# A change to a kernel

A Trainium2 kernel in raw Bass. Each change is traced through the code before it is run; then its result is given, and at the end why.

## The inputs

From the reference program:

~~~python
D_MODEL = 1024
BATCH = 1
SEQ = 512
DEPTH = 2
N_BRANCH = 4
BRANCH_WIDTH = D_MODEL // 2
POOL_WINDOWS = (2, 4, 8, 16)
POOL_GROUPS = len(POOL_WINDOWS)
POOL_GROUP_DIM = BRANCH_WIDTH // POOL_GROUPS
HGRN_HEAD_DIM = 128
HGRN_HEADS = BRANCH_WIDTH // HGRN_HEAD_DIM
HGRN_CHUNK = 64
GMLP_CHUNK = 128
GMLP_GROUPS = 4
GMLP_GROUP_DIM = BRANCH_WIDTH // GMLP_GROUPS
FOX_HEAD_DIM = 128
FOX_HEADS = BRANCH_WIDTH // FOX_HEAD_DIM
FOX_BLOCK = 128
N_IN = BRANCH_WIDTH * (1 + 4 + 2 + 3) + FOX_HEADS
PEER_HEADS = 8
PEER_N_KEYS = 128
PEER_N_EXPERTS = PEER_N_KEYS * PEER_N_KEYS
PEER_TOPK = 16
PEER_QUERY_DIM = 256
PEER_HALF = PEER_QUERY_DIM // 2
PEER_BLOCK = 128
ALPHA = (2.0 * DEPTH) ** 0.25
BETA = (8.0 * DEPTH) ** -0.25
LN_EPS = 1e-5
RMS_EPS = 1e-6
NEG_BIG = -1e30
kernel_name = "hybrid_pool_hgrn2_gmlp_fox_peer_deepnorm"
_drawn_inputs = setup_inputs
def setup_inputs(seed: int = 0) -> dict:
    key = jax.random.key(seed)
    ks = jax.random.split(key, 24)
    f32 = jnp.float32
    L, D, W = DEPTH, D_MODEL, BRANCH_WIDTH
    def nrm(k, shape, scale):
        return jax.random.normal(k, shape, f32) * scale
    return {
        "x": nrm(ks[0], (BATCH, SEQ, D), 1.0),
        "w_in": nrm(ks[1], (L, D, N_IN), D ** -0.5),
        "b_fox_f": nrm(ks[2], (L, FOX_HEADS), 0.1),
        "pool_w": nrm(ks[3], (L, POOL_GROUPS, POOL_GROUP_DIM, POOL_GROUP_DIM), POOL_GROUP_DIM ** -0.5),
        "pool_scale": 1.0 + nrm(ks[4], (L, W), 0.02),
        "hgrn_lb_logits": nrm(ks[5], (L, W), 0.1),
        "hgrn_norm_g": 1.0 + nrm(ks[6], (L, HGRN_HEAD_DIM), 0.02),
        "gmlp_ln_g": 1.0 + nrm(ks[7], (L, W), 0.02),
        "gmlp_ln_b": nrm(ks[8], (L, W), 0.02),
        "gmlp_ws": nrm(ks[9], (L, GMLP_GROUPS, GMLP_CHUNK, GMLP_CHUNK), 0.02),
        "gmlp_bs": 1.0 + nrm(ks[10], (L, GMLP_GROUPS, GMLP_CHUNK), 0.01),
        "w_gate": nrm(ks[11], (L, D, N_BRANCH * D), D ** -0.5),
        "b_gate": nrm(ks[12], (L, N_BRANCH * D), 0.02),
        "w_branch": nrm(ks[13], (L, N_BRANCH, W, D), BETA * W ** -0.5),
        "w_out": nrm(ks[14], (L, D, D), BETA * D ** -0.5),
        "ln1_g": 1.0 + nrm(ks[15], (L, D), 0.02),
        "ln1_b": nrm(ks[16], (L, D), 0.02),
        "peer_wq": nrm(ks[17], (L, D, PEER_HEADS * PEER_QUERY_DIM), D ** -0.5),
        "peer_keys": nrm(ks[18], (L, 2, PEER_HEADS, PEER_N_KEYS, PEER_HALF), PEER_HALF ** -0.5),
        "peer_u": nrm(ks[19], (L, PEER_N_EXPERTS, D), D ** -0.5),
        "peer_v": nrm(ks[20], (L, PEER_N_EXPERTS, D), BETA),
        "ln2_g": 1.0 + nrm(ks[21], (L, D), 0.02),
        "ln2_b": nrm(ks[22], (L, D), 0.02),
    }
def setup_inputs(seed=0):
    import zlib
    import numpy as np
    out = dict(_drawn_inputs(seed))
    spreads = {}
    factors = {'b_fox_f': 3.092,
     'pool_scale': 3.573,
     'hgrn_lb_logits': 8.0,
     'hgrn_norm_g': 4.133,
     'gmlp_ln_g': 29.332,
     'gmlp_ln_b': 29.96,
     'gmlp_bs': 14.59,
     'b_gate': 4.354}
    for name, (base, spread) in spreads.items():
        noise = np.random.default_rng([zlib.crc32(name.encode()), seed]).standard_normal(out[name].shape)
        drawn = base * np.exp(spread * noise) if base else spread * noise
        out[name] = __import__('jax').numpy.asarray(drawn.astype(out[name].dtype))
    for name, factor in factors.items():
        out[name] = (out[name] * factor).astype(out[name].dtype)
    return out
~~~

## The kernel

This version passes the check below. Parts that the changes do not touch are left out, as marked.

~~~python
import math
from contextlib import ExitStack
import concourse.bass as bass
from concourse import mybir
F32 = mybir.dt.float32
F32R = mybir.dt.float32r
U32 = mybir.dt.uint32
U16 = mybir.dt.uint16
ALU = mybir.AluOpType
ACT = mybir.ActivationFunctionType
AX = mybir.AxisListType.X
ds = bass.ds
P = 128
D_MODEL = 1024
SEQ = 512
DEPTH = 2
KT = D_MODEL // P
NT = SEQ // P
W = D_MODEL // 2
WT = W // P
# ... lines 21 to 58 left out
def make_link(eng, sem, start=0):
# ... lines 60 to 66 left out
def as_f32(v):
    return v.bitcast(F32)
def matmul_split(nc, out, lhsT, rhs, first, last):
    (lh, ll), (rh, rl) = lhsT, rhs
    nc.tensor.matmul(out, lh, rl, start=first, stop=False)
    nc.tensor.matmul(out, lh, rh, start=False, stop=False)
    return nc.tensor.matmul(out, ll, rh, start=False, stop=last)
# ... lines 74 to 77 left out
def build_program(nc, a):
    with ExitStack() as whole:
# ... lines 80 to 91 left out
        sem = Signals()
        layers_seen = {}
        def sb(ctx, name, shape, dt=F32, side="left"):
            n = layers_seen[name] = layers_seen.get(name, -1) + 1
            return ctx.enter_context(nc.sbuf_tensor(f"{name}_{n}" if n else name, shape, dt, side=side))
        bank = [whole.enter_context(nc.psum_tensor(f"bank{i}", [P, 512], F32)) for i in range(8)]
# ... lines 98 to 102 left out
        xh = sb(whole, "xT_high", [P, KT, SEQ], F32R)
        xl = sb(whole, "xT_low", [P, KT, SEQ], F32R)
        ident = sb(whole, "ident", [P, P])
# ... lines 106 to 180 left out
        fmax, fsum = (sb(whole, n, [P, 16], side="right") for n in ("fmax", "fsum"))
# ... lines 182 to 185 left out
        class Norm:
# ... lines 187 to 194 left out
            def tokens(self, t):
                return self.x_near[:, t - 1, :] if t else x_far[:]
            def normalize(self, dve, link, t, add, before=lambda half: None):
# ... lines 198 to 208 left out
                V.tensor_scalar(self.std[:, t:t + 1], self.mv[:, t, 1:2], LN_EPS, None, ALU.add).then_inc(s["var_ready"], 1)
                if t == self.rows_at[0]:
                    dve.wait_ge(s["rows_in"], self.rows_at[1])
                link(V.scalar_tensor_tensor(out=rt, in0=tok, scalar=self.mv[:, t, 0:1], in1=self.g_row,
                                            op0=ALU.subtract, op1=ALU.mult))
                dve.wait_ge(s["std_ready"], t + 1)
                link(V.reciprocal(self.rstd[:, t:t + 1], self.std[:, t:t + 1]))
                V.scalar_tensor_tensor(out=tok, in0=rt, scalar=self.rstd[:, t:t + 1], in1=self.b_row,
                                       op0=ALU.mult, op1=ALU.add).then_inc(s["x_ready"], 1)
# ... lines 218 to 220 left out
            def turn(self, t):
                for half in range(2):
                    for q in range(4):
                        k = 4 * half + q
                        tr = nc.tensor.transpose(bank[2 * t + half][:, q * P:(q + 1) * P],
                                                 self.tokens(t)[:, k * P:(k + 1) * P], ident[:])
                    tr.then_inc(self.s["turned"], 1)
            def high(self, act, t):
                for half in range(2):
                    act.wait_ge(self.s["turned"], 2 * t + half + 1)
                    nc.scalar.activation(xh[:, 4 * half:4 * half + 4, t * P:(t + 1) * P],
                                         bank[2 * t + half][:].rearrange("p (q n) -> p q n", q=4), ACT.Copy).then_inc(self.s["high_done"], 1)
            def low(self, dve, t):
                for half in range(2):
                    part = (slice(None), slice(4 * half, 4 * half + 4), slice(t * P, (t + 1) * P))
                    dve.wait_ge(self.s["high_done"], 2 * t + half + 1)
                    nc.vector.tensor_tensor(xl[part], bank[2 * t + half][:].rearrange("p (q n) -> p q n", q=4), as_f32(xh[part]),
                                            ALU.subtract).then_inc(self.s["low_done"], 1)
# ... lines 239 to 245 stand in the diff
                raw = first_block[0].rearrange("p (r k n) -> p r k n", r=2, n=512)
# ... lines 247 to 262 stand in the diff
                    return 2 * n_T + b if j == 0 else 2 * n_T + 2 + b
                with nc.Block() as block:
                    @block.sync
                    def _(sp):
                        def load(j, b):
                            for r in range(2):
                                if 2 * j + b:
                                    sp.wait_ge(w_low, 4 * j + 2 * b + r - 1)
                                sp.dma_start(raw[:, r], a["w_in"][layer, block_of(j, b)][:, 4 * r:4 * r + 4, :]).then_inc(loaded[r], 16)
                        def store(t):
                            if layer:
                                sp.wait_ge(s["x_ready"], t + 1)
                                sp.dma_start(a["x_res"][:, t], norm.tokens(t)).then_inc(s["x_out"], 16)
                        if layer:
                            sp.dma_start(norm.g_row, a["ln2_g"][layer - 1].partition_broadcast(P)).then_inc(s["rows_in"], 16)
                            sp.dma_start(norm.b_row, a["ln2_b"][layer - 1].partition_broadcast(P)).then_inc(s["rows_in"], 16)
                            for t in range(1, NT):
                                sp.dma_start(norm.tokens(t), a["x_mid"][:, t - 1]).then_inc(x_in[t], 16)
                        else:
                            for t in range(NT):
                                sp.dma_start(norm.tokens(t), a["x"].rearrange("o (t p) d -> p (o t) d", p=P)[:, t]).then_inc(x_in[t], 16)
                                if t == 0:
                                    load(0, 0)
# ... lines 286 to 292 stand in the diff
                        store(2)
                        store(3)
                        for r in range(2):
                            sp.wait_ge(w_low, 5 + r)
                            sp.dma_start(raw[:, r], a["w_in"][layer, 1][:, 4 * r:4 * r + 4, :]).then_inc(loaded[r], 16)
                        with sp.Fori(0, n_T - 1) as i:
                            for b in range(2):
                                for r in range(2):
                                    sp.wait_ge(w_low, 4 * i + 2 * b + r + 7)
                                    sp.dma_start(raw[:, r], a["w_in"][layer, 2 * i + b + 2][:, 4 * r:4 * r + 4, :]).then_inc(loaded[r], 16)
                        for b in range(2):
                            load(n_pairs - 1, b)
# ... lines 305 to 310 stand in the diff
                        def turn(t):
                            if layer:
                                pe.wait_ge(s["x_ready"], t + 1)
                            else:
                                if t == 0:
# ... lines 316 to 318 left out
                        def first(t, b):
                            tok = slice(t * P, (t + 1) * P)
                            for k in range(KT):
                                if k % 4 == 0:
                                    pe.wait_ge(s["low_done"], 2 * t + (2 if b else k // 4 + 1))
                                    pe.wait_ge(w_low, 2 * b + k // 4 + 1)
# ... lines 325 to 335 stand in the diff
                                            pe.wait_ge(w_low, 4 * j + 2 * b + k // 4 + 1)
                                        x2 = (xh[:, k, cols], xl[:, k, cols]) if token_major else (xh[:, k, :], xl[:, k, :])
                                        w2 = ((wh[b][:, k, :], wl[b][:, k, :]) if token_major else
                                              (wh[b][:, k, cols], wl[b][:, k, cols]))
                                        lhsT, rhs = (x2, w2) if token_major else (w2, x2)
                                        mm = matmul_split(nc, bank[n][:], lhsT, rhs, k == 0, k == KT - 1)
                                    mm.then_inc(mm_done, 1)
# ... lines 343 to 347 left out
                                first(t, 1)
                            if t + 1 < NT:
                                turn(t + 1)
                            if layer == 0 or t:
                                first(t, 1)
# ... lines 353 to 364 stand in the diff
                    def pairs_after_first(eng, split, copy, scaled, parity):
                        def out(j, b, dst, first, copy=copy):
                            for n in range(4 * b + parity, 4 * b + 4, 2):
                                eng.wait_ge(mm_done, 8 * j + n + 1)
                                copy(dst[:, 2 * (j - first) + n // 4, n % 4, :], bank[n][:]).then_inc(kept[parity], 1)
                        if layer:
                            eng.wait_ge(s["x_out"], 16 * NT)
                        with eng.Fori(1, n_T) as j:
                            out(j, 0, projT, 1)
                            split(j + 1, 0)
                            out(j, 1, projT, 1)
                            split(j + 1, 1)
                        out(n_T, 0, projT, 1)
                        split(n_pairs - 1, 0)
                        out(n_T, 1, projT, 1, scaled)
                        split(n_pairs - 1, 1)
                        for b in range(2):
                            out(n_pairs - 1, b, projN, n_pairs - 2)
                    @block.scalar
                    def _(act):
                        def copy(o, i):
                            return nc.scalar.activation(o, i, ACT.Copy)
                        def scaled(o, i):
                            return nc.scalar.activation(o, i, ACT.Copy, scale=FOX_SCALE)
                        def high(j, b):
                            if isinstance(j, int) and j == 1:
                                act.wait_ge(mm_done, 7 + b)
                            elif not isinstance(j, int) or j:
                                act.wait_ge(mm_done, 8 * j + 4 * b - 4)
                            for r in range(2):
                                act.wait_ge(loaded[r], 32 * j + 16 * b + 16)
                                nc.scalar.activation(wh[b][:, 4 * r:4 * r + 4, :], raw[:, r], ACT.Copy).then_inc(w_high, 1)
# ... lines 397 to 404 left out
                                norm.high(act, t)
                            if t:
                                keep_first(act, copy, 0, t - 1)
                        high(1, 0)
                        keep_first(act, copy, 0, NT - 1)
# ... lines 410 to 418 stand in the diff
                    @block.vector
                    def _(dve):
                        link = make_link(dve, s["chain"])
                        def copy(o, i):
                            return nc.vector.tensor_copy(o, i)
                        def scaled(o, i):
                            return nc.vector.tensor_scalar(o, i, FOX_SCALE, None, ALU.mult)
                        def low(j, b):
                            for r in range(2):
                                dve.wait_ge(w_high, 4 * j + 2 * b + r + 1)
                                nc.vector.tensor_tensor(wl[b][:, 4 * r:4 * r + 4, :], raw[:, r], as_f32(wh[b][:, 4 * r:4 * r + 4, :]),
                                                        ALU.subtract).then_inc(w_low, 1)
                        for t in range(NT):
                            if layer and t:
                                dve.wait_ge(x_in[t], 16)
                                norm.normalize(dve, link, t, add=True)
# ... lines 435 to 439 left out
                                norm.low(dve, t)
                            if t:
                                keep_first(dve, copy, 1, t - 1)
                        low(1, 0)
                        keep_first(dve, copy, 1, NT - 1)
# ... lines 445 to 456 stand in the diff
                        if layer == 0:
                            constants(nc, pool, None, None, once, lbl, lb_work, lb_exp)
                        else:
                            pool.dma_reset()
                            peer_before.clear(pool)
        def query_stage(layer, merged, early, keys, mixed, qT, load_next, raw, wo_in):
            with ExitStack() as ctx:
                wh = sb(ctx, "qs_wh", [P, KT * D_MODEL], F32R)
                wl = sb(ctx, "qs_wl", [P, KT * D_MODEL], F32R)
                wo_raw, wo_h, wo_l = (v[:].rearrange("p (k n) -> p k n", n=D_MODEL) for v in (raw, wh, wl))
# ... lines 467 to 470 left out
                norm = Norm(ctx, "qs", early[:, 0:DT, :], early[:, DT:DT + 2, :], *rows)
                s, pj = norm.s, project_sems()
                loaded, w_high, w_low, mm_done, kept = (pj[n] for n in ("loaded", "w_high", "w_low", "mm_done", "kept"))
# ... lines 474 to 477 left out
                with nc.Block() as block:
                    @block.sync
                    def _(sp):
# ... lines 481 to 484 left out
                        sp.dma_start(early[:, 0:DT, :], x_dram[:, 1:]).then_inc(x_in, 16)
                        sp.dma_start(norm.g_row, a["ln1_g"][layer].partition_broadcast(P)).then_inc(s["rows_in"], 16)
                        sp.dma_start(norm.b_row, a["ln1_b"][layer].partition_broadcast(P)).then_inc(s["rows_in"], 16)
# ... lines 488 to 494 left out
                        def store(t):
                            sp.wait_ge(s["x_ready"], t + 1)
                            sp.dma_start(a["x_mid"][:, t - 1], norm.tokens(t)).then_inc(s["x_out"], 16)
# ... lines 498 to 507 left out
                    def _(pe):
# ... lines 509 to 532 left out
                        def half_tokens(n, part):
# ... lines 534 to 540 left out
                            if part:
                                mm.then_inc(mm_done, 1)
# ... lines 543 to 558 left out
                        for n in range(8):
                            b, cols = n // 4, slice(n % 4 * P, (n % 4 + 1) * P)
                            pe.wait_ge(kept[n % 2], n // 2 + 1)
# ... lines 562 to 566 left out
                            mm.then_inc(mm_done, 1)
                    def keep(eng, copy, i, b, parity):
                        for n in range(4 * b + parity, 4 * b + 4, 2):
                            eng.wait_ge(mm_done, 8 * i + n + 1)
                            copy(qT[:, 2 * i + b, n % 4, :], bank[n][:]).then_inc(kept[parity], 1)
                    @block.scalar
                    def _(act):
                        def copy(o, i):
                            return nc.scalar.activation(o, i, ACT.Copy)
                        def high(i, b):
                            if i:
                                act.wait_ge(mm_done, 4 * b + 4)
# ... lines 579 to 582 left out
                            for r in range(2):
                                act.wait_ge(loaded[r], 32 * i + 16 * b + 16)
                                nc.scalar.activation(wq_h[:, b, 4 * r:4 * r + 4, :], wq_raw[:, r], ACT.Copy).then_inc(w_high, 1)
                        nc.scalar.activation(mh[:, 0, :], merged[:, 0, :], ACT.Copy).then_inc(wo_high, 1)
                        for k in range(1, KT):
                            nc.scalar.activation(mh[:, k, :], merged[:, k, :], ACT.Copy)
                            act.wait_ge(wo_in[k // 2], 16)
                            nc.scalar.activation(wo_h[:, k, :], wo_raw[:, k % 4, :], ACT.Copy).then_inc(wo_high, 1)
# ... lines 591 to 606 left out
                    def _(dve):
# ... lines 608 to 610 left out
                        def low(i, b, parts=range(2)):
                            for r in parts:
                                dve.wait_ge(w_high, 4 * i + 2 * b + r + 1)
                                nc.vector.tensor_tensor(wq_l[:, b, 4 * r:4 * r + 4, :], wq_raw[:, r], as_f32(wq_h[:, b, 4 * r:4 * r + 4, :]),
                                                        ALU.subtract).then_inc(w_low, 1)
# ... lines 616 to 622 left out
                        for k in range(KT):
                            dve.wait_ge(wo_high, k + 1)
                            nc.vector.tensor_tensor(ml[:, k, :], merged[:, k, :], as_f32(mh[:, k, :]), ALU.subtract).then_inc(mixed_low, 1)
                            if k == 0:
                                dve.wait_ge(wo_first, 1)
                            nc.vector.tensor_tensor(wo_l[:, k, :], wo_raw[:, k % 4, :], as_f32(wo_h[:, k, :]),
                                                    ALU.subtract).then_inc(wo_low, 1)
# ... lines 630 to 645 left out
        peer = None
        kept = ExitStack()
        first_block = [sb(kept, "first_raw", [P, KT * 512], side="right")[:], sb(kept, "first_high", [P, KT * 512], F32R, side="right")[:],
                       sb(kept, "first_low", [P, KT * 512], F32R, side="right")[:]]
        for layer in range(DEPTH):
            with ExitStack() as upper:
                with ExitStack() as mix:
                    projT = sb(mix, "projT", [P, 6, 4, SEQ])
                    mixing = Signals()
                    with ExitStack() as ctx:
# ... lines 656 to 669 stand in the diff
                        merging = ([sem(f"mg_loaded{b}") for b in range(2)], *(sem(f"mg_{n}") for n in ("w_high", "w_low", "br_high")))
                        first_w, first_branch = mixer_stage(nc, a, layer, sb, mixing, merging, gate0, bank, (xh, xl), x_far, projT, projN, ffT, ident, ident_r, lvl_mask, neg_mask, head_sel,
                                    pool_rc, scan_keep, one_minus_lb, minus_rest, fmax, fsum)
                    kept = ExitStack()
                    merged = sb(kept, "merged", [P, KT, SEQ], side="right")
                    ur = merged[:].rearrange("p k n -> p (k n)").rearrange("p (c k n) -> p c k n", c=EC, k=KT)
                    projecting = ExitStack()
                    w_raw = sb(projecting, "w_raw", [P, 4 * D_MODEL], side="right")
# ... lines 678 to 683 left out
                    merge_stage(nc, a, layer, sb, sem, bank, projT, xh, xl, x_far, first_w, first_branch, merged, w_raw, wo_in, clear_entered)
                    mixing.release()
                peer = Signals()
                def first_u(stage, group):
                    def load(sp, r):
                        half = slice(EC // 2 * r, EC // 2 * (r + 1))
                        sp.dma_start(ur[:, half], a["peer_u"][layer, group, :, half]).then_inc(peer(f"{stage}_u_in{r}"), 16)
                    return load
                far = Far(nc, a, layer, sb, peer, upper, x_far)
                with ExitStack() as ffn:
# ... lines 694 to 696 left out
                    with ExitStack() as ctx:
# ... lines 698 to 702 left out
                        def load_next(sp):
                            sp.dma_start(keys[:], a["peer_keys"][layer]).then_inc(peer("rt_keys_in"), 16)
# ... lines 705 to 714 left out
                first_block = [merged[:].rearrange("p k n -> p (k n)"), *(v[:].rearrange("p c k n -> p (c k n)") for v in (uh, ul))]
# ... lines 716 to 718 left out
                experts_stage(nc, a, layer, sb, peer, bank, xh, xl, u, far, storing, sem, closing_norm, first_block, project_sems())
        kept.close()
def merge_stage(nc, a, layer, sb, sem, bank, projT, xh, xl, spare, first_w, first_branch, merged, wo_raw, wo_in, clear_entered):
    KW = KT + WT
    with ExitStack() as ctx:
# ... lines 724 to 776 left out
        with nc.Block() as block:
# ... lines 778 to 855 left out
            def _(act):
                act.sem_inc(gated, 2)
                def split_branch(m, parts=None):
# ... lines 859 to 862 left out
                    for part in parts or [slice(0, WT)]:
                        nc.scalar.activation(brh[:, m % 2, part], projT[:, m, part], ACT.Copy).then_inc(br_high, 1)
                def high(n, b):
# ... lines 866 to 870 left out
                    nc.scalar.activation(wh[:, b, needed(n)], raw_of(n, b), ACT.Copy).then_inc(w_high, 1)
                split_branch(0, [slice(k, k + 1) for k in range(2, WT)])
                nc.scalar.activation(projT[:, T_FQ, WT - 1, :], bank[7][:], ACT.Copy).then_inc(last_head, 1)
# ... lines 874 to 898 left out
            def _(dve):
# ... lines 900 to 903 left out
                def split_branch(m, k=None):
                    if m == 2:
                        dve.wait_ge(br_high, WT + 2 + k)
                        V.tensor_tensor(brl[:, 0, k], projT[:, 2, k], as_f32(brh[:, 0, k]), ALU.subtract).then_inc(br_low, 1)
                        return
                    if m:
# ... lines 910 to 912 left out
                        V.tensor_tensor(brl[:, m % 2], projT[:, m], as_f32(brh[:, m % 2]), ALU.subtract).then_inc(br_low, 1)
                        return
                    for k in range(WT):
                        dve.wait_ge(br_high, k + 1)
                        V.tensor_tensor(brl[:, 0, k], projT[:, 0, k], as_f32(high_of(0, k)), ALU.subtract).then_inc(br_low, 1)
                def low(n, b):
                    dve.wait_ge(w_high, n + 1)
                    V.tensor_tensor(wl[:, b, needed(n)], raw_of(n, b), as_f32(wh[:, b, needed(n)]),
                                    ALU.subtract).then_inc(w_low, 1)
                split_branch(0)
                for m in range(4):
                    if m in (0, 2):
                        split_branch(m + 1)
                    def products(n, dt, b, last=False):
# ... lines 927 to 932 left out
                        else:
                            V.tensor_tensor(prod[:, b, :], gate[:, b, :], bank[2 + b][:], ALU.mult).then_inc(prods, 1)
                            dve.wait_ge(prods, n + 3)
                            V.tensor_tensor(merged[:, ds(dt, 1), :], merged[:, ds(dt, 1), :], prod[:, b:b + 1, :], ALU.add).then_inc(added, 1)
# ... lines 937 to 948 left out
class HiddenAhead:
    def __init__(self, nc, a, layer, ctx, sb, sem, bank, x, u, load_next, stage, first, groups, next_stage):
        self.nc, self.a, self.layer, self.bank, self.x, self.first = nc, a, layer, bank, x, first
        self.ur, self.uh, self.ul = u
        self.load_next, self.groups = load_next, groups
# ... lines 954 to 987 left out
    def high(self, act, n, c):
        act.wait_ge(self.u_in[c // (EC // 2)], 16 * n + 16)
        act.wait_ge(self.h_mm, EC * n + c + 1)
        self.nc.scalar.activation(self.uh[:, c], self.ur[:, c], ACT.Copy).then_inc(self.u_high, 1)
    def low(self, eng, n, c):
        eng.wait_ge(self.u_high, EC * n + c + 1)
        eng.tensor_tensor(self.ul[:, c], self.ur[:, c], as_f32(self.uh[:, c]), ALU.subtract).then_inc(self.u_low, 1)
    def multiply(self, pe, n, c, part=slice(0, KT)):
        xh, xl = self.x
# ... lines 997 to 1004 left out
    def high_for_next(self, act, c):
        act.wait_ge(self.next_in, 16)
        act.wait_ge(self.h_mm, EC * self.groups + c + 1)
        self.nc.scalar.activation(self.uh[:, c], self.ur[:, c], ACT.Copy).then_inc(self.next_high, 1)
    def low_for_next(self, eng, c):
        eng.wait_ge(self.next_high, c + 1)
        eng.tensor_tensor(self.ul[:, c], self.ur[:, c], as_f32(self.uh[:, c]), ALU.subtract).then_inc(self.next_low, 1)
    def multiply_for_next(self, pe, c):
        xh, xl = self.x
# ... lines 1014 to 1023 left out
class Far:
# ... lines 1025 to 1030 left out
        self.dots = sb(ctx, "far_dots", [P, PAIRS])
# ... lines 1032 to 1044 left out
    def dot(self, dve, m):
        dve.wait_ge(self.landed[m % RING], 16 * (m // RING) + 16)
        row = self.rows[:, m % RING, :]
        self.nc.vector.tensor_tensor_reduce(out=row, in0=row, in1=self.x[:], scale=1.0, scalar=0.0, op0=ALU.mult, op1=ALU.add,
                                            accum_out=self.dots[:, m:m + 1]).then_inc(self.used, 1)
    def activate(self, act):
        act.wait_ge(self.used, PAIRS)
        self.nc.scalar.activation(self.dots[:], self.dots[:], ACT.Gelu_apprx_tanh).then_inc(self.acted, 1)
    def weigh(self, dve):
# ... lines 1054 to 1057 left out
        V.tensor_tensor(self.dots[:], self.dots[:], self.gate[:], ALU.mult).then_inc(self.weighed, 1)
        dve.wait_ge(self.weighed, 1)
    def add(self, dve, m):
        dve.wait_ge(self.landed[m % RING], 16 * (m // RING) + 16)
        dve.wait_ge(self.used, m)
        self.nc.vector.scalar_tensor_tensor(out=self.x[:], in0=self.rows[:, m % RING, :], scalar=self.dots[:, m - PAIRS:m - PAIRS + 1],
                                            in1=self.x[:], op0=ALU.mult, op1=ALU.add).then_inc(self.used, 1)
def route_stage(nc, a, layer, sb, sem, bank, qT, keys, x, u, load_next, ident, iota_row, rowT, colT, gateT, far):
    H, K = PEER_HEADS, TOPK
    with ExitStack() as ctx:
# ... lines 1068 to 1080 left out
        row, col = found[:, 0, 0, :], found[:, 1, 0, :]
# ... lines 1082 to 1093 left out
        ahead = HiddenAhead(nc, a, layer, ctx, sb, sem, bank, x, u, load_next, "rt", 0, AHEAD_ROUTE, "sp")
# ... lines 1095 to 1284 left out
def spread_stage(nc, a, layer, sb, sem, bank, x, u, load_next, iota_row, rowT, colT, gateT):
    STEP = 16
    with ExitStack() as ctx:
        ahead = HiddenAhead(nc, a, layer, ctx, sb, sem, bank, x, u, load_next, "sp", AHEAD_ROUTE, AHEAD_SPREAD, "ex")
# ... lines 1289 to 1298 left out
        kept = sem("sp_kept")
# ... lines 1300 to 1441 left out
        norm = closing_norm(ctx)
# ... lines 1443 to 1734 left out
def mixer_stage(nc, a, layer, sb, sem, merging, gate0, bank, x, spare, projT, projN, ffT, ident, ident_r, lvl_mask, neg_mask, head_sel,
# ... lines 1736 to 1738 left out
    with ExitStack() as ctx:
# ... lines 1740 to 1793 left out
        after = ([(("level", i), 2) for i in range(NL + 1)] + [(("keys", 0), 1)] + [(("tile", t), 1) for t in range(NT)]
                 + [(("norm", 0), 2)])
# ... lines 1796 to 1805 left out
        def load_gate(sp, n):
# ... lines 1807 to 1852 left out
        with nc.Block() as block:
# ... lines 1854 to 2030 left out
            def _(act):
                A = nc.scalar.activation
                link = make_link(act, chain_a)
                def keep_head(s):
                    if s > 3 and (s - 3) % NT == 0:
                        act.wait_ge(fx_o, s - 3)
                        A(fq[:, (s - 3) // NT - 1, :], bank[7][:], ACT.Copy).then_inc(fx_kept, 1)
                def exponentials(s):
                    if s < UNITS:
# ... lines 2040 to 2043 left out
                        A(prob[:, s % 3, 0:cols], bank[4 + s % 2][:, 0:cols], ACT.Exp, bias=fmax[:, s:s + 1],
                          accum_out=fsum[:, s:s + 1]).then_inc(fx_exp, 1)
                def keep_turned(n):
                    if 0 <= n < UNITS:
# ... lines 2048 to 2051 left out
                        A(probT[:, n % 2, 0:cols], bank[6][:, 0:cols], ACT.Copy).then_inc(fx_pt, 1)
# ... lines 2053 to 2056 left out
                A(flat(k), flat(k), ACT.Sigmoid, scale=-1.0).then_inc(sig_done, 1)
# ... lines 2058 to 2060 left out
                A(fz[0:WT, :], ffT[:], ACT.Abs, bias=b_fox[:, 0:1]).then_inc(fz_abs, 1)
# ... lines 2062 to 2076 left out
                for g in range(WT):
                    act.wait_ge(pool_mm, g + 1)
                    A(pin[:, g, :], bank[4 + g][:], ACT.Copy, scale=pool_scale[:, g:g + 1]).then_inc(pool_kept, 1)
# ... lines 2080 to 2115 left out
                for t in range(NT):
                    act.wait_ge(kd_turned, t + 1)
                    A(tmp[1][:, t, :], bank[(NT * (NL + 1) + t) % 3][:], ACT.Copy).then_inc(kd_kept, 1)
                fox(10)
                keep_gate(act, 12)
                for t in range(NT):
                    act.wait_ge(o_mm, t + 1)
                    A(tmp[0][:, t, :], bank[t % 2][:], ACT.Copy).then_inc(o_kept, 1)
# ... lines 2124 to 2136 left out
                A(gl_wh[:, 0], spare[:].rearrange("p (k n) -> p k n", n=P), ACT.Copy).then_inc(mg_w_high, 2)
                act.wait_ge(fx_mm, UNITS)
                A(forget_q[:], projT[:, T_POOL, 0:2], ACT.Copy).then_inc(mg_br_high, 2)
# ... lines 2140 to 2142 left out
                for t in range(NT):
                    act.wait_ge(o_turned, t + 1)
                    A(q[:, :, t * P:(t + 1) * P], bank[t if t < 3 else 4][:].rearrange("p (h n) -> p h n", h=WT), ACT.Copy,
                      scale=norm_g[:, 0:1])
            @block.vector
            def _(dve):
# ... lines 2149 to 2167 left out
                def exponents(i):
# ... lines 2169 to 2175 left out
                    V.tensor_tensor(x[:, :, 1, :], b[:, :, 1, :], anchor, ALU.subtract).then_inc(lvl_d, 1)
                src = pin
                for i, w in enumerate(POOL_WINDOWS):
                    dst, sh = tmp[i % 2][:], w // 2
# ... lines 2180 to 2183 left out
                    V.scalar_tensor_tensor(out=pin[:, i, 16:], in0=dst[:, i, 16:], scalar=1.0 / w,
                                           in1=pin[:, i, 16:], op0=ALU.mult, op1=ALU.subtract).then_inc(diff_ready, 1)
# ... lines 2186 to 2206 left out
                V.tensor_scalar(gstd[:], gmv[:, :, 1], LN_EPS, None, ALU.add).then_inc(gvar, 1)
# ... lines 2208 to 2229 left out
                V.tensor_tensor(bs_row[:], bs_row[:], bank[2][:].rearrange("p (g n) -> p g n", g=WT), ALU.add).then_inc(bias_added, 1)
# ... lines 2231 to 2233 left out
                for g in range(WT):
                    dve.wait_ge(gm_mm, g + 1)
                    V.scalar_tensor_tensor(out=prob[:, g % 2, :].rearrange("p (t n) -> p t n", t=NT),
                                           in0=bank[6 + g % 2][:].rearrange("p (t n) -> p t n", t=NT), scalar=lng[:, g:g + 1],
                                           in1=bs_row[:, g:g + 1, :].to_broadcast([P, NT, P]), op0=ALU.mult, op1=ALU.add).then_inc(gm_used, 1)
# ... lines 2239 to 2277 left out
                V.tensor_tensor(tmp[0][:].rearrange(d4, r=DIAG), b8,
                                b8[:, :, DIAG // 2 - 1:DIAG // 2].to_broadcast([P, n8, DIAG]), ALU.subtract).then_inc(lvl_d, 1)
# ... lines 2280 to 2291 left out
                V.tensor_tensor(tmp[0][:].rearrange("p h (t n) -> p (h t) n", n=P),
                                bt[:, :, P - 1:P].to_broadcast([P, WT * NT, P]), bt, ALU.subtract).then_inc(kd_d, 1)
# ... lines 2294 to 2321 left out
                link(V.tensor_reduce(ss[:], sq.rearrange("p t (h n) -> p t h n", h=WT), AX, ALU.add))
                V.tensor_scalar(ss[:], ss[:], 1.0 / P, RMS_EPS, ALU.mult, ALU.add).then_inc(ss_ready, 1)
# ... lines 2324 to 2331 left out
                V.tensor_tensor(gl_wl[:, 0], spare[:].rearrange("p (k n) -> p k n", n=P), as_f32(gl_wh[:, 0]),
                                ALU.subtract).then_inc(mg_w_low, 2)
    return (gl_wh[:, 0], gl_wl[:, 0]), forget_q
def _layout(x, shape, order):
    import numpy as np
    return np.ascontiguousarray(np.asarray(x).reshape(shape).transpose(order))
def kernel(**inputs):
    import numpy as np
    import concourse.bacc as bacc
    from concourse.bass_utils import run_bass_kernel_spmd
    L = DEPTH
    i = {n: np.asarray(x) for n, x in inputs.items()}
    w_in = i["w_in"]
    blocks = w_in[:, :, :10 * W].reshape(L, KT, P, 10, W)[:, :, :, list(W_IN_ORDER), :]
    arrays = {
# ... lines 2347 to 2353 stand in the diff
        "hgrn_norm_g": _layout(i["hgrn_norm_g"], (L, P, 1), (0, 1, 2)),
        "gmlp_ln_g": _layout(i["gmlp_ln_g"], (L, WT, P), (0, 2, 1)),
        "gmlp_ln_b": np.ascontiguousarray(i["gmlp_ln_b"]),
        "gmlp_ws": _layout(i["gmlp_ws"], (L, WT, P, P), (0, 3, 1, 2)),
        "gmlp_bs": _layout(i["gmlp_bs"], (L, WT * P), (0, 1)),
        "b_gate": _layout(i["b_gate"], (L, 4, KT, P), (0, 3, 2, 1)),
        "w_merge": np.ascontiguousarray(np.concatenate(
            [i["w_gate"].reshape(L, KT, P, 4, KT, P).transpose(0, 3, 4, 2, 1, 5),
             i["w_branch"].reshape(L, 4, WT, P, KT, P).transpose(0, 1, 4, 3, 2, 5)], axis=4)),
        "w_out": _layout(i["w_out"], (L, KT, P, D_MODEL), (0, 2, 1, 3)),
        "peer_wq": _layout(i["peer_wq"], (L, KT, P, 4, 512), (0, 3, 2, 1, 4)),
        "peer_keys": _layout(i["peer_keys"], (L, 2, PEER_HEADS, P, P), (0, 4, 2, 1, 3)).reshape(L, P, N_LISTS, P),
        "peer_u": _layout(i["peer_u"], (L, P, NG, EC, KT, P), (0, 2, 5, 3, 4, 1)),
        "peer_v": _layout(i["peer_v"], (L, P, P, D_MODEL), (0, 1, 2, 3)),
        "peer_u_rows": np.ascontiguousarray(i["peer_u"].reshape(L * N_EXPERTS, D_MODEL)),
# ... lines 2369 to 2376 left out
    a["x_res"] = nc.dram_tensor("x_res_scratch", (P, NT, D_MODEL), F32, kind="Internal").ap()
    a["x_mid"] = nc.dram_tensor("x_mid_scratch", (P, DT, D_MODEL), F32, kind="Internal").ap()
# ... lines 2379 to 2382 left out
~~~

## The check

Each version is built for the chip and then run in the instruction-level simulator with its race detector on. The run must end, and the outputs must be finite and agree with the reference within bounds. A version can fail by a data race, a semaphore race, a deadlock, NaN or inf, wrong values, a read of memory that it has not written, or a refusal by the build. The simulator fills memory that was never written with NaN and refuses most reads of bytes that still belong to an earlier tile.

## Change 1, to the kernel above

~~~diff
--- before.py
+++ after.py
@@ -239,7 +239,7 @@
         def project_sems():
             return dict(loaded=[sem(f"pj_w_loaded{r}") for r in range(2)], w_high=sem("pj_w_high"), w_low=sem("pj_w_low"),
                         mm_done=sem("pj_mm_done"), kept=(sem("pj_kept_a"), sem("pj_kept_v")))
-        def enter_stage(layer, projT, projN, w_ff, ffT, peer_before, load_next, first_block, gate0_raw, gate0, signals):
+        def enter_stage(layer, projT, projN, ffT, peer_before, load_next, first_block, gate0_raw, gate0, signals):
             n_T, n_N = 3, 2
             n_pairs = n_T + n_N
             with ExitStack() as ctx:
@@ -247,16 +247,17 @@
                 wh, wl = ([v.rearrange("p (k n) -> p k n", n=512), sb(ctx, name, [P, KT, 512], F32R)[:]]
                           for name, v in zip(("in_wh", "in_wl"), first_block[1:]))
                 lbl, lb_work, lb_exp = (sb(ctx, n, [P, c, WT]) for n, c in (("lb_logits", DEPTH), ("lb_work", 4), ("lb_exp", DEPTH)))
-                sh = sb(ctx, "in_sh", [P, KT, WT], F32R)
-                sl = sb(ctx, "in_sl", [P, KT, WT], F32R)
+                dots = sb(ctx, "in_dots", [P, NT, WT])
+                w_ff = projN[:, 2:4].rearrange("p b t n -> p (b t n)").rearrange("p (h d) -> p h d", d=D_MODEL)
                 early = projT[:].rearrange("p b q n -> p (b q n)")
+                products = [early[:, D_MODEL * i:D_MODEL * (i + 1)] for i in (8, 9)]
                 parts = [early[:, D_MODEL * i:D_MODEL * j] for i, j in ((0, 3), (3, 5), (5, 6), (6, 7))]
                 norm = Norm(ctx, "in", parts[0].rearrange("p (t d) -> p t d", d=D_MODEL),
                             parts[1].rearrange("p (t d) -> p t d", d=D_MODEL), parts[2], parts[3], rows_at=(1, 64))
                 s, pj = norm.s, project_sems()
                 gate0_in, gate0_high, gate0_low = signals
                 loaded, w_high, w_low, mm_done, kept = (pj[n] for n in ("loaded", "w_high", "w_low", "mm_done", "kept"))
-                small_in, small_h, small_l = sem("pj_small_in"), sem("pj_small_h"), sem("pj_small_l")
+                ff_in, ff_dots, ff_turned = sem("pj_ff_in"), sem("pj_ff_dots"), sem("pj_ff_turned")
                 x_in = [sem(f"ln_in{t}") for t in range(NT)]
                 once = {n: sem(f"cn_{n}") for n in ("ident_done", "dve_chain", "pool_chain", "lb_in", "lb_shift", "lb_expd", "rc_seed")}
                 def block_of(j, b):
@@ -286,7 +287,7 @@
                             sp.dma_start(lbl[:], a["hgrn_lb_logits"]).then_inc(once["lb_in"], 16)
                             load(0, 1)
                         store(1)
-                        sp.dma_start(w_ff[:], a["w_ff"][layer]).then_inc(small_in, 16)
+                        sp.dma_start(w_ff, a["w_ff"][layer].partition_broadcast(P)).then_inc(ff_in, 16)
                         for r in range(2):
                             sp.wait_ge(w_low, 3 + r)
                             sp.dma_start(raw[:, r], a["w_in"][layer, 0][:, 4 * r:4 * r + 4, :]).then_inc(loaded[r], 16)
@@ -305,6 +306,7 @@
                         if layer:
                             sp.wait_ge(s["x_out"], 16 * NT)
                         sp.wait_ge(s["turned"], 2)
+                        sp.wait_ge(ff_dots, WT)
                         load_next(sp)
                     @block.tensor
                     def _(pe):
@@ -325,11 +327,19 @@
                                 mm = matmul_split(nc, bank[2 * t + b][:], (xh[:, k, tok], xl[:, k, tok]), (wh[b][:, k, :], wl[b][:, k, :]),
                                                   k == 0, k == KT - 1)
                             mm.then_inc(mm_done, 1)
+                        def turn_dots():
+                            pe.wait_ge(ff_dots, NT * WT)
+                            pe.wait_ge(kept[0], 4 * n_pairs - 3)
+                            for t in range(NT):
+                                tr = nc.tensor.transpose(bank[0][0:WT, t * P:(t + 1) * P], dots[:, t, :], ident[:])
+                            tr.then_inc(ff_turned, 1)
                         def pair(j, token_major):
                             for b in range(2):
                                 for q in range(4):
                                     n = 4 * b + q
                                     cols = slice(q * P, (q + 1) * P)
+                                    if token_major and n == 7:
+                                        turn_dots()
                                     pe.wait_ge(kept[n % 2], 4 * (j - 1) + n // 2 + 1)
                                     for k in range(KT):
                                         if q == 0 and k % 4 == 0:
@@ -353,12 +363,6 @@
                         with pe.Fori(1, n_T + 1) as j:
                             pair(j, False)
                         pair(n_pairs - 1, True)
-                        pe.wait_ge(small_l, 1)
-                        pe.wait_ge(kept[0], 4 * n_pairs - 3)
-                        for k in range(KT):
-                            mm = matmul_split(nc, bank[0][0:WT, :], (sh[:, k, :], sl[:, k, :]), (xh[:, k, :], xl[:, k, :]),
-                                              k == 0, k == KT - 1)
-                        mm.then_inc(mm_done, 1)
                     def keep_first(eng, copy, parity, t):
                         eng.wait_ge(mm_done, 2 * t + parity + 1)
                         copy(projN[:, parity, t, :], bank[2 * t + parity][:]).then_inc(kept[parity], 1)
@@ -410,9 +414,8 @@
                         high(1, 1)
                         if layer == 0:
                             constants(nc, None, None, act, once, lbl, lb_work, lb_exp)
+                        act.wait_ge(ff_dots, NT * WT)
                         pairs_after_first(act, high, copy, scaled, 0)
-                        act.wait_ge(small_in, 16)
-                        nc.scalar.activation(sh[:], w_ff[:], ACT.Copy).then_inc(small_h, 1)
                         act.wait_ge(mm_done, 8 * n_pairs - 4)
                         act.wait_ge(gate0_in, 16)
                         nc.scalar.activation(gate0[0], gate0_raw, ACT.Copy).then_inc(gate0_high, 1)
@@ -445,12 +448,19 @@
                         low(1, 1)
                         if layer == 0:
                             constants(nc, None, dve, None, once, lbl, lb_work, lb_exp)
+                        dve.wait_ge(ff_in, 16)
+                        for t in range(NT):
+                            for h in range(WT):
+                                if t or h > 1:
+                                    dve.wait_ge(ff_dots, WT * t + h - 1)
+                                nc.vector.tensor_tensor_reduce(out=products[h % 2], in0=norm.tokens(t), in1=w_ff[:, h, :], scale=1.0, scalar=0.0,
+                                                               op0=ALU.mult, op1=ALU.add,
+                                                               accum_out=dots[:, t, h:h + 1]).then_inc(ff_dots, 1)
+                        dve.wait_ge(ff_dots, NT * WT)
                         pairs_after_first(dve, low, copy, scaled, 1)
-                        dve.wait_ge(small_h, 1)
-                        nc.vector.tensor_tensor(sl[:], w_ff[:], as_f32(sh[:]), ALU.subtract).then_inc(small_l, 1)
                         dve.wait_ge(gate0_high, 1)
                         nc.vector.tensor_tensor(gate0[1], gate0_raw, as_f32(gate0[0]), ALU.subtract).then_inc(gate0_low, 1)
-                        dve.wait_ge(mm_done, 8 * n_pairs + 1)
+                        dve.wait_ge(ff_turned, 1)
                         nc.vector.tensor_copy(ffT[:], bank[0][0:WT, :])
                     @block.gpsimd
                     def _(pool):
@@ -656,14 +666,13 @@
                         projN = sb(ctx, "projN", [P, 4, NT, W])
                         ffT = sb(ctx, "ffT", [WT, SEQ])
                         with ExitStack() as c2:
-                            w_ff = sb(c2, "w_ff", [P, KT, WT], side="right")
                             def load_gate(sp):
                                 sp.dma_start(x_far[:].rearrange("p (k n) -> p k n", n=P), a["w_merge"][layer, 0, 0, :, 0:KT]).then_inc(mixing("mx_gl_in0"), 16)
                             gate0_raw = x_far[:].rearrange("p (k n) -> p k n", n=P)
                             gate0 = [first_block[1][:, at:at + KT * P].rearrange("p (k n) -> p k n", n=P)
                                      for at in GATE0_AT]
                             signals = [mixing(f"mx_gl_{n}") for n in ("in0", "high", "low")]
-                            enter_stage(layer, projT, projN, w_ff, ffT, peer, load_gate, first_block, gate0_raw, gate0, signals)
+                            enter_stage(layer, projT, projN, ffT, peer, load_gate, first_block, gate0_raw, gate0, signals)
                         kept.close()
                         if peer:
                             peer.release()
@@ -2347,7 +2356,7 @@
         "x": np.ascontiguousarray(i["x"]),
         "hgrn_lb_logits": _layout(i["hgrn_lb_logits"], (L, WT, P), (2, 0, 1)),
         "w_in": np.ascontiguousarray(blocks.transpose(0, 3, 2, 1, 4)),
-        "w_ff": _layout(w_in[:, :, 10 * W:], (L, KT, P, WT), (0, 2, 1, 3)),
+        "w_ff": _layout(w_in[:, :, 10 * W:], (L, D_MODEL, WT), (0, 2, 1)),
         "b_fox_f": _layout(i["b_fox_f"], (L, WT, 1), (0, 1, 2)),
         "pool_w": _layout(i["pool_w"], (L, WT, P, P), (0, 2, 1, 3)),
         "pool_scale": _layout(i["pool_scale"], (L, WT, P), (0, 2, 1)),
~~~

### Trace

1. Hunks in diff order.
 - `enter_stage` drops its `w_ff` parameter.
 - `sh` and `sl` go and `dots` [P, NT, WT] arrives. `w_ff` becomes a view of `projN[:, 2:4]`, and `products` two views of `early` (`projT`). `ff_in`, `ff_dots`, `ff_turned` replace the three small semaphores.
 - SP loads `w_ff` with `partition_broadcast(P)`, incrementing `ff_in`.
 - SP adds `sp.wait_ge(ff_dots, WT)` before `load_next`.
 - PE adds `turn_dots`, writing bank 0 partitions 0 to 3, placed before n = 7 of the token-major pair. The closing matmul group and its `mm_done` go.
 - ACT waits for `ff_dots` 16 and loses its `sh` copy.
 - DVE adds 16 `tensor_tensor_reduce` instructions and loses `sl`. Its last wait becomes `ff_turned`.
 - The caller drops the right-side `w_ff`. The host layout becomes (L, WT, D_MODEL).

2. Shapes. `projN` is [P, 4, 4, 512], so `projN[:, 2:4]` has 2·4·512 = 4096 contiguous elements, viewed as 4 heads of 1024. The host array `(L, D_MODEL, WT), (0, 2, 1)` is (2, 4, 1024), so one layer is [4, 1024] and its broadcast [128, 4, 1024]. The sizes agree. Each row is contiguous on both sides, and the partitions are in dim 0. `projT` has 6·4·512 = 12288 elements. `products` take 8192 to 10239, while the norm's parts end at 7168. No overlap.

 On each partition, `dots[:, t, h]` is the sum over d of token row d times weight d of head h. That is the forget projection, with no cross-partition reduction. SBUF falls: 128 bytes each for `sh`, `sl` and the old `w_ff` go, and `dots` takes 64.

3. Is `w_ff` overwritten before its reads? `keep_first` writes `projN[:, parity, t, :]`, planes 0 and 1 only. Planes 2 and 3 are written by `out(n_pairs - 1, b, projN, n_pairs - 2)`: index 2·(4−3)+b = 2 or 3. Both callers of `pairs_after_first` have waited for `ff_dots` 16 by then, which ACT and DVE now do just before the call. The DMA itself is followed by `dve.wait_ge(ff_in, 16)`, the full increment that the Trainium skill's DMA page asks for before data counts as landed. No other printed writer touches the planes in between.

4. Are the token rows ready for the dots? For layer 0, DVE does not wait on `x_in` in a printed line. Yet `norm.low(dve, t)` waits `high_done` 2t+2, ACT signalled that after `turned` 2t+2, and `turned` comes from transposes that read the same tile. PE's layer-0 wait for the input load is in lines 316 to 318, left out; those transposes need it already. For layer 1, `normalize` writes `tok` on DVE and signals `x_ready`. The RAW on DVE itself matters, because the Trainium skill's VectorE page says DRAIN does not make same-engine read-after-write safe. The chain `x_ready` → PE `turn` → `turned` → ACT → `high_done` → DVE closes it for t = 1, 2, 3. Tile 0 is in `x_far`, read by `turn(0)` after `x_ready` 1, and goes the same way.

5. `products` is a scratch output written alternately. With n = 4t+h the wait is `ff_dots >= n - 1`.
 - n = 0 and 1: no wait, different slots.
 - n = 2: waits 1, so instruction 0 has finished with slot 0.
 - n = 4 (t = 1, h = 0): waits 3, so instruction 2 has finished.
 - n = 15: waits 14, so instruction 13 has finished with slot 1.
 `accum_out` columns are distinct. All inputs are fp32 SBUF tensors on partitions 0 to 127, so both start in quadrant 0. The instruction has the same form as `Far.dot`, and is legal operand by operand: no PSUM operand, equal widths of 1024. Write-after-write is ordered.

6. Does anything overwrite tokens or products while a dot runs? `out(j, 0, projT, 1)` starts on ACT and DVE after `ff_dots` 16. For layer 1 the stores read tokens too, and the existing `x_out` wait stays. `x_far` is rewritten by `load_gate`. Is a count of 4 enough? Tile 0's four dots are n = 0 to 3, the first four increments, and only DVE increments. The skill's page on PSUM lists VectorE's queue as strict FIFO, and each increment fires on completion, so 4 means tile 0 is finished. `turned` 2 covers the transposes. Closed by `sp.wait_ge(ff_dots, WT)`.

7. Could the new waits form a cycle? The `w_ff` DMA follows `store(1)`, needing at most `x_ready` 2, produced in DVE's token loop. It precedes the loads waiting for `w_low` 3 and 4, and none of its predecessors needs a dot. DVE reaches the dots after `low(1, 1)`, whose inputs come from the loads waiting for `w_low` 5 and 6, satisfied by `low(1, 0)` (counts 5 and 6). ACT runs `high(1, 1)` before its new wait. PE's pair 1 needs `kept` counts up to 4, from `keep_first`, and `w_low` up to 8. None sits behind `ff_dots`. SP's wait for `ff_dots` 4 comes after all weight loads. No cycle.

8. Bank 0 under `turn_dots`. `kept[0]` counts 4 per pair: 4 after `keep_first`, 16 after pairs 1 to 3, and 17 when ACT has copied bank 0 of pair 4. `4 * n_pairs - 3` is 17. Can ACT reach that copy while PE waits? It needs `mm_done` 33, given when n = 0 of pair 4 ended. Ahead of it `split(n_pairs - 1, 1)` needs `mm_done` 32 and loaded halves, which depend on DVE `w_low` from earlier splits. PE waits at n = 7, after issuing n = 0 to 6. So 17 arrives.

 Is the pending wait for n = 7 affected? It follows unchanged, on `kept[1]` 4·3+3+1 = 16, supplied by pair 3. The n = 7 group accumulates in bank 7, so the transposes in bank 0 cannot clear its bits; they also precede its first matmul.

9. Transposes: `dots[:, t, :]` is [128, 4], the output [4, 128] in `bank[0][0:4, t*128...]`, with the fp32 `ident` that `turn` uses. Four together fill 512 columns of one bank. Nothing accumulates there, so clearing bits loses nothing. `pe.wait_ge(ff_dots, NT * WT)` orders the reads after all 16 writes. The increment sits on the last transpose, and the skill says matmuls complete in program order.

10. DVE's end: `out(4, 1)` takes banks 5 and 7 with `mm_done` up to 40. PE issues exactly 8·5 = 40, and the former wait for 41 is gone with its producer. ACT's `8 * n_pairs - 4` is 36, reached. Then `ff_turned` 1 orders `tensor_copy(ffT, bank[0][0:WT])`; PE's only later work is bank 7, a different bank.

11. Reuse in layer 1: the three new semaphores come from the same `sem` object as the removed ones. The clearing code is left out, so this is not judged beyond that. No printed use of `small_*`, `sh` or `sl` remains.

12. Forecast: every new access has an ordering line. The riskiest is the placement of weights and scratch inside `projN` and `projT`, closed by the `ff_dots` 16 waits ahead of both `pairs_after_first` calls. The next is `x_far`'s reload, closed by `ff_dots` 4. Remaining doubt is the unseen `Signals` clearing and the 2-D `partition_broadcast`. The version is expected to pass.

Verdict before the run: it passes the check (chance of passing: 88 in 100).

### Result

The version passed the check. It also gave the right result on a Trainium2 chip.

## Why change 1 passed

A near version failed with a data race:

~~~text
RaceCondition: Single-core race (core 0)
WRITE(projT) without proper synchronization with prior op WRITE(projT) which is DVE instruction #44, but this WRITE is only synchronized with DVE instructions through #42.
Prior Instruction I-1071 : DVE TENSOR_TENSOR_REDUCE wait:S[pj_ff_in]>=16 out=[dt.float32@projT_set+8192:[[12288, 128], [1, 1024]], dt.float32@in_dots_set:[[16, 128], [1, 1]]] in=[dt.float32@x_far_set:[[1024, 128], [1, 1024]], dt.float32@projN_set+4096:[[8192, 128], [1, 1024]], 0, 1] isa_opcode=174 verify=True op_name=TENSOR_TENSOR_REDUCE rd1_en=True subdim=0 shape=CustomDveShape.TTSS imm2=0.0 row=1 perf_max=0 stateful=False 
[cut]
~~~

From that version to this one:

~~~diff
--- before.py
+++ after.py
@@ -251,5 +251,5 @@
                 w_ff = projN[:, 2:4].rearrange("p b t n -> p (b t n)").rearrange("p (h d) -> p h d", d=D_MODEL)
                 early = projT[:].rearrange("p b q n -> p (b q n)")
-                product = early[:, D_MODEL * 8:D_MODEL * 9]
+                products = [early[:, D_MODEL * i:D_MODEL * (i + 1)] for i in (8, 9)]
                 parts = [early[:, D_MODEL * i:D_MODEL * j] for i, j in ((0, 3), (3, 5), (5, 6), (6, 7))]
                 norm = Norm(ctx, "in", parts[0].rearrange("p (t d) -> p t d", d=D_MODEL),
@@ -307,4 +307,5 @@
                             sp.wait_ge(s["x_out"], 16 * NT)
                         sp.wait_ge(s["turned"], 2)
+                        sp.wait_ge(ff_dots, WT)
                         load_next(sp)
                     @block.tensor
@@ -451,5 +452,7 @@
                         for t in range(NT):
                             for h in range(WT):
-                                nc.vector.tensor_tensor_reduce(out=product, in0=norm.tokens(t), in1=w_ff[:, h, :], scale=1.0, scalar=0.0,
+                                if t or h > 1:
+                                    dve.wait_ge(ff_dots, WT * t + h - 1)
+                                nc.vector.tensor_tensor_reduce(out=products[h % 2], in0=norm.tokens(t), in1=w_ff[:, h, :], scale=1.0, scalar=0.0,
                                                                op0=ALU.mult, op1=ALU.add,
                                                                accum_out=dots[:, t, h:h + 1]).then_inc(ff_dots, 1)
~~~

The easiest place to break is the scratch output of the 16 added dots. Each `tensor_tensor_reduce` must write a full 1024-element product besides its `accum_out` column, and the products go to unused parts of `projT`. In this version `out=products[h % 2]` alternates between two regions, and `dve.wait_ge(ff_dots, WT * t + h - 1)` holds dot n = 4t + h until n − 1 dots are done. That covers dot n − 2, the last writer of the same region.

The near version wrote every product to one `product` at elements 8192 to 9215, with no wait between dots. The message names I-1071, a DVE `TENSOR_TENSOR_REDUCE` writing `projT_set+8192` with tokens from `x_far_set` and weights at `projN_set+4096`: the first dot. A later write of `projT` was synchronized with DVE only through #42, while I-1071 is #44. The second instruction is cut off; likely it is the next dot. The rule comes from the message: program order on DVE does not count as ordering two writes of the same bytes.

The near version also lacked `sp.wait_ge(ff_dots, WT)` before `load_next`, which reloads `x_far`.

The trace in hindsight. The forecast was right. Step 5 decided it: it recounted the two scratch regions and the wait of n − 1, and step 6 closed the `x_far` reload with the count of 4.



Step 4 rested on left-out lines for layer 0's input wait, and step 11 on the unseen clearing. The pass settles both for the simulator, along with the 2-D `partition_broadcast`.

To carry over. When a reducing VectorE instruction also writes a full-size scratch output, check that successive writes of that scratch are ordered by a wait or an explicit drain, even on one engine.
